# A change to a kernel

A Trainium2 kernel in raw Bass. Each change is traced through the code before it is run; then its result is given, and at the end why.

## The inputs

From the reference program:

~~~python
D_MODEL = 1024
BATCH = 1
SEQ = 256
DEPTH = 2
DA_HEADS = 4
DA_HEAD_DIM = 64
DA_WIDTH = DA_HEADS * 2 * DA_HEAD_DIM
CONV_CH = 512
CONV_WIDTH = 31
SB_HEADS = 8
SB_HEAD_DIM = 64
SB_WIDTH = SB_HEADS * SB_HEAD_DIM
N_BRANCH = 3
Q_BLOCK = 128
ROPE_THETA = 10000.0
MAX_POS_OFFSET = 1024
EPS = 1e-6
NEG_INF = -1e30
IN_SIZES = (DA_WIDTH, DA_WIDTH, DA_WIDTH, 2 * CONV_CH, SB_WIDTH, SB_WIDTH, SB_WIDTH, N_BRANCH * D_MODEL)
IN_COLS = sum(IN_SIZES)
IN_SPLITS = tuple(int(v) for v in np.cumsum(IN_SIZES)[:-1])
N_EXPERTS = 64
TOP_K = 8
N_GROUPS = 8
TOPK_GROUPS = 4
EXPERT_FF = 256
SHARED_FF = 256
ROUTED_SCALE = 2.5
EXPERT_BLOCK = 128
CTX_LEN = 256
GRID_W = 64
N_EVEN = (DEPTH + 1) // 2
N_ODD = DEPTH // 2
M_HEADS = 4
M_HEAD_DIM = D_MODEL // M_HEADS
M_WIDTH = M_HEADS * M_HEAD_DIM
M_CHUNK = 128
M_CONV = 3
P_WINDOWS = (2, 4, 8, 16)
P_GROUPS = len(P_WINDOWS)
P_GROUP_DIM = D_MODEL // P_GROUPS
P_WIDTH = P_GROUPS * P_GROUP_DIM
AB_WIDTH = M_WIDTH + P_WIDTH
def setup_inputs(seed=0):
    out = dict(first_inputs(seed))
    for name, value in second_inputs(seed + 1).items():
        if name != "x":
            out[name + "_2"] = value
    return out
def setup_inputs(seed=0):
    import zlib
    import numpy as np
    out = dict(_drawn_inputs(seed))
    spreads = {}
    factors = {'norm_mix_g': 4.078,
     'qn_g': 5.141,
     'kn_g': 6.735,
     'lam_q1': 4.167,
     'lam_k1': 6.063,
     'subln_g': 4.576,
     'b_dw': 5.315,
     'conv_ln_g': 6.273,
     'conv_ln_b': 8.0,
     'b_proj_b': 5.381,
     'g_pre_2': 3.778,
     'g_post_2': 7.163,
     'ab_mnorm_2': 22.421,
     'ab_pool_scale_2': 8.0,
     'c_sink_2': 64.0,
     'lam_q2': 2.858}
    for name, (base, spread) in spreads.items():
        noise = np.random.default_rng([zlib.crc32(name.encode()), seed]).standard_normal(out[name].shape)
        drawn = base * np.exp(spread * noise) if base else spread * noise
        out[name] = __import__('jax').numpy.asarray(drawn.astype(out[name].dtype))
    for name, factor in factors.items():
        out[name] = (out[name] * factor).astype(out[name].dtype)
    return out
~~~

## The kernel

This version passes the check below. Parts that the changes do not touch are left out, as marked.

~~~python
import itertools
import math
from contextlib import ExitStack
import numpy as np
import concourse.bass as bass
from concourse import mybir
F32 = mybir.dt.float32
F32R = mybir.dt.float32r
I32 = mybir.dt.int32
U32 = mybir.dt.uint32
ALU = mybir.AluOpType
ACT = mybir.ActivationFunctionType
AX = mybir.AxisListType.X
P = 128
D = 1024
NEG = -1.0e30
EPS = 1e-6
UNIT = 2048
UNITS = 11
LAYERS = 2
EXPERTS = 64
SLOTS = 64
MORE = 36
FIXED = 6
ALONE = 2
NARROW = 32
ORDER = (2, 2, 2, 2, 4, 4, 1, 2, 4, 2, 2, 2, 4, 2, 2, 4, 2, 2, 4, 1, 2, 4, 2, 2, 4)
# ... lines 28 to 30 left out
CONSTS_PASS = 20
FILL = [(n, g) for g in range(1, 4) for n in ("pin", "pgate")] + [(n, hd) for hd in range(4) for n in ("q", "k", "v", "o", "z")]
FILL_COL = {"pin": 5, "pgate": 6, "q": 0, "k": 1, "v": 2, "o": 3, "z": 4}
FILL_OF = range(13), range(13, 26)
FILL_PASS = dict(enumerate([p for p in range(2, 24) if ORDER[p] > 2 or p in (3, 7, 10, 13, 16, 22)][:13]))
FILL_PASS |= {13 + n: p for n, p in FILL_PASS.items()}
FILL_AT = [{FILL_PASS[n]: n for n in of} for of in FILL_OF]
# ... lines 38 to 47 left out
def passes():
    out, at = [], {1: FIXED, 2: FIXED + ALONE, 4: NARROW}
    for p, n in enumerate(ORDER):
        first = 2 * p
        if first >= FIXED:
            first = at[n]
# ... lines 54 to 56 left out
    assert sorted(r for of in out for r, _ in of) == list(range(EXPERTS))
    assert all(room_for(r) == c.stop - c.start for of in out for r, c in of)
    return out
PASS = passes()
CONST_COLS = {}
def make_consts():
    p = np.arange(P)
    cols = []
    at = [0]
# ... lines 66 to 73 left out
    half = np.zeros((P, P))
# ... lines 75 to 90 left out
    before = np.where(p[:, None] < p[None, :], 0.0, NEG)
# ... lines 92 to 128 left out
        self.sem, self.name, self.table, self.ps, self.n = sem, name, table, ps, 0
# ... lines 130 to 137 left out
    def also(self, *key):
        assert key not in self.table, key
        self.table[key] = (self.sem, self.n)
    def all(self):
        return self.sem, self.n
class Kit:
    def __init__(self, nc, ctx, I, consts, out):
        self.nc, self.ctx, self.I, self.consts, self.out = nc, ctx, I, consts, out
        self.te, self.ac, self.ve, self.gp, self.sp = nc.tensor, nc.scalar, nc.vector, nc.gpsimd, nc.sync
        self.ev, self.ps = {}, {}
        self.pe = Signal(self.sem("matmul_done"), "pe", self.ev, self.ps)
        self.act = Signal(self.sem("act_done"), "act", self.ev, self.ps)
# ... lines 150 to 160 left out
        self.rot, self.turn, self.te_seen = list(range(8)), 0, {}
        self.items, self.flat, self.after = [], {}, {}
# ... lines 163 to 168 left out
    def bank(self, *until, only=None):
        if only is None:
            only = self.rot[self.turn % len(self.rot)]
            self.turn += 1
        for key in self.until[only]:
            sem, value = yield key
            if self.te_seen.get(sem.name, 0) < value:
                self.te.wait_ge(sem, value)
                self.te_seen[sem.name] = value
        self.until[only] = until
        return self.banks[only]
    def plan(self, key, units, parts, place=None):
        self.items.append((key, units, parts, place))
# ... lines 182 to 185 left out
        if self.over or (self.need is not None and self.need not in K.ev):
# ... lines 187 to 193 left out
def run(K, programs, lasting=()):
# ... lines 195 to 201 left out
    assert not stuck, (stuck, [p.need for p in lasting])
# ... lines 203 to 213 left out
    for _ in range(n):
        yield PAUSE
def meet(K, eng, own, name, wait=True):
    K.ev[("end", name, own.name)] = own.all()
    if wait:
        for other in ("pe", "act", "dve", "pool"):
            sem, value = yield ("end", name, other)
            if value > 0 and not (other == "pe" and own.name == "pe"):
                eng.wait_ge(sem, value)
def products(te, o, pairs, first=True, last=True, lax=False):
    for i, (l, r) in enumerate(pairs):
        ins = te.matmul(o, l, r, start=(first and i == 0), stop=(last and i == len(pairs) - 1), skip_group_check=lax)
    return ins
class Arena:
    def __init__(self, K, at=0):
        self.K, self.at = K, at
# ... lines 230 to 239 left out
def memory(K):
    nc, ctx = K.nc, K.ctx
    late = CONST_COLS["band"][0]
    K.cst = K.sb("cst", [P, late + 2048])
    K.cst_place = K.cst[:, late:late + 2048]
    K.ring_t = K.sb("ring", [P, UNITS * UNIT])
    K.x_halves = K.sb("xT", [P, 2, 8, 256])
    K.xT = K.x_halves[:, 1]
    K.hT_at = nc.sbuf_base
    K.hT = K.sb("hT", [P, 4096])
    K.par = K.sb("par", [P, 938])
    K.by_rank = [K.sb("by_rank", [P, EXPERTS])[:, :].bitcast(I32)] * LAYERS
    K.ar_at = nc.sbuf_base
    K.ar = K.sb("ar", [P, AR_COLS])
    K.banks = [ctx.enter_context(nc.psum_tensor(f"ps{i}", [P, 512], F32)) for i in range(8)]
    K.wdw = [K.sb(f"wdw{l}", [P, 124]) for l in range(LAYERS)]
    K.pmisc = K.sb("pmisc", [P, P])
    K.turns = K.sb("turns", [P, 512])
    K.cosT, K.sinT = K.turns[:, 0:256], K.turns[:, 256:512]
    K.turns_kept = nc.dram_tensor("turns_kept", (P, 512), F32).ap()
    K.hc_kept = nc.dram_tensor("hc_kept", (P, 2048), F32).ap()
    K.ctx_parts = nc.dram_tensor("ctx_parts", (P, 512 * len(FILL)), F32).ap()
    K.landed = [K.sem(f"ring_landed{i}") for i in range(2 * UNITS)]
    K.direct_kept = nc.dram_tensor("direct_kept", (8, D), F32).ap()
    K.s_direct, K.n_direct = [K.sem(f"direct_row_kept{n}") for n in range(3)], [0] * 3
    K.s_direct_col, K.n_direct_col = K.sem("direct_cols"), 0
    K.mod_kept = [nc.dram_tensor(f"mod_kept{i}", (8, D), F32).ap() for i in range(4)]
    K.s_more = [[K.sem(f"more_landed{l}{i}") for i in range(2)] for l in range(LAYERS)]
    K.more = [[Signal(K.sem(f"more_{n}{l}"), n, K.ev, K.ps) for n in ("pe", "act", "dve")] for l in range(LAYERS)]
    K.h = K.hT[:, 0:2048].rearrange("p (k t) -> p k t", k=8)
    K.merged = K.hT[:, 2048:4096].rearrange("p (k t) -> p k t", k=8)
    K.ident, K.ones = C(K, "ident"), C(K, "ones")
    at = [0]
    def col(n):
        a = K.par[:, at[0]:at[0] + n]
        at[0] += n
        assert at[0] <= 938
        return a
    K.craw = col(24).rearrange("p (c k) -> p c k", c=3)
    K.cact = col(24).rearrange("p (c k) -> p c k", c=3)
    K.bmod = [col(48).rearrange("p (j k) -> p j k", j=6) for _ in range(LAYERS)]
    K.bmod2 = [col(24).rearrange("p (j k) -> p j k", j=3) for _ in range(2)]
    K.gmix, K.gffn, K.gpre, K.gpost = [[col(8) for _ in range(2)] for _ in range(4)]
    K.brow = [col(64) for _ in range(LAYERS)]
    K.bgate, K.sink = col(4), col(16)
    K.mods = [col(48).rearrange("p (c j k) -> p c j k", c=1, j=6) for _ in range(LAYERS)]
    K.mods2 = [col(48).rearrange("p (c j k) -> p c j k", c=2, j=3) for _ in range(2)]
    K.neglam, K.sublnS = [[col(1) for _ in range(LAYERS)] for _ in range(2)]
    K.lams, K.lexp = col(4), col(4)
    K.amix, K.affn = [[col(8) for _ in range(LAYERS)] for _ in range(2)]
    K.sc2, K.gt2 = [[col(16).rearrange("p (s k) -> p s k", s=2) for _ in range(2)] for _ in range(2)]
    K.e_x, K.t_x = [[col(MORE)] * LAYERS for _ in range(2)]
    K.e_int = [col(1).bitcast(I32) for _ in range(LAYERS)]
    K.n_int = [col(1).bitcast(I32) for _ in range(LAYERS)]
    K.ctx_st = col(4)
def C(K, name):
    o, n = CONST_COLS[name]
# ... lines 297 to 318 stand in the diff
    def cols(key, w, c0, n, units):
        src = w.rearrange("(p k) n -> p k n", k=8)[:, :, c0:c0 + n]
        K.plan(key, units, [(lambda f: k_major(f, n), src)])
    def gate(l, b, after=((), ())):
        for q in range(2):
            cols(("in", l, 4 + b, q), I["w_in"][l], (4 + b) * D + q * 512, 512, 2)
            direct(l, after[q])
    def direct(l, ns):
        for _, j_l, j, q in direct_items(l, ns):
            cols(("mod", j_l, j, q), I["w_mod"][j_l], j * D + q * 512, 512, 2)
    def half(key, w, q):
        src = w.rearrange("(k p) n -> p k n", k=8)[:, 4 * q:4 * q + 4, :]
        K.plan(key, 2, [(lambda f: k_major(f, D, 4), src)])
    def rows(key, w, k, units):
        src = w.rearrange("(c p) n -> p c n", c=k)
        K.plan(key, units, [(lambda f: k_major(f, src.shape[2], k), src)])
    def shared(l):
# ... lines 336 to 381 stand in the diff
    abw = I["ab_w_in_2"][0]
    def mod(name, l, j):
        for q in range(2):
            cols((name, l, j, q), I["w_mod" if name == "mod" else "w_mod_2"][l], j * D + q * 512, 512, 2)
    for j in (1, 0):
        mod("mod", 0, j)
    for l in range(LAYERS):
        for key in early_at(l, "norm"):
            mod(*key)
        for b, after in ((1, ("va", "ua")), (2, ("ug", "qc")), (0, (None, "qk")), (3, (None, "vc"))):
            for q in range(2):
                cols(("in", l, b, q), I["w_in"][l], b * D + q * 512, 512, 2)
                for key in early_at(l, after[q]):
                    mod(*key)
        if l == 0:
            K.plan(("ctx",), 1, [(lambda f: f.rearrange("p (i d) -> p i d", i=2),
                                  I["ctx_2"][0].rearrange("(i p) d -> p i d", p=P))], (K.cst_place, []))
        gate(l, 0, ((0,), (1,)))
        gate(l, 1, ((2,), (3,)))
        for b, n in enumerate(("w_proj_a", "w_proj_b", "w_proj_c")):
# ... lines 402 to 406 left out
        for q in range(2):
            half(("out", l, q), I["w_out"][l], q)
        cols(("router", l), I["w_router"][l], 0, EXPERTS, 1)
        shared(l)
        if l == 1:
            K.plan(("hc",), 1, [(lambda f: f, K.hc_kept)],
                   (K.hc.rearrange("p k t -> p (k t)"), [("merged", 1, 0, 7), ("hc_kept",)]))
        experts(l)
    cols(("gates",), abw, 7 * D, 16, 1)
    for g in range(4):
        if g > 0:
            ctx_parts(("ctx_pool", g), FILL.index(("pin", g)), 2)
        cols(("pin", g), abw, 5 * D + g * 256, 256, 1)
        cols(("pgate", g), abw, 6 * D + g * 256, 256, 1)
        if g == 1:
            rows(("poolw",), I["ab_pool_w_2"][0].rearrange("g c d -> (g c) d"), 8, 1)
    for h in range(4):
        for n, b in (("q", 0), ("k", 1), ("v", 2), ("o", 3), ("z", 4)):
            if n in ("q", "v"):
                ctx_parts(("ctx_qk" if n == "q" else "ctx_head", h), FILL.index((n, h)), 2 if n == "q" else 3)
            cols((n, h), abw, b * D + h * 256, 256, 1)
    for j in (1, 0):
        rows(("about", j), I["ab_w_out_2"][0, j * D:(j + 1) * D, :], 8, 4)
    cw = I["c_w_in_2"][0]
    for j in range(4):
        cols(("cq", j), cw, j * 256, 256, 1)
# ... lines 433 to 439 stand in the diff
        under = [x for x in live if x[0] < pos + units and pos < x[1]]
        live = [x for x in live if x not in under] + [(pos, pos + units, key)]
        K.flat[key] = K.ring_t[:, pos * UNIT:(pos + units) * UNIT]
        K.loads.append((key, [("used", *x[2]) for x in under] + K.after.get(key, []), [(dst(K.flat[key]), src) for dst, src in parts]))
# ... lines 444 to 461 stand in the diff
def sp_program(K):
    sp, landed = K.sp, K.landed
    sp.dma_start(K.cst[:, 0:FIRST], K.consts[:, 0:FIRST]).then_inc(K.s_first, 16)
    sp.dma_start(K.xin, K.I["x"][0].rearrange("(i p) d -> p i d", p=P)).then_inc(K.s_x, 16)
    sp.dma_start(K.bmod[0], K.I["b_mod"][0].rearrange("(j p k) -> p j k", j=6, k=8)).then_inc(K.s_part, 16)
# ... lines 467 to 480 stand in the diff
        K.ev[("ring", *key)] = (landed[k], counts[k])
    for i in range(2):
        for q in range(2):
# ... lines 484 to 487 left out
def start_memory(K):
    arena = Arena(K, 10360)
    K.rows, K.lamrow, K.posi = arena(3, P), arena(8, 64), arena(256)
    K.posf, K.ang, K.rn, K.wrap = [arena(256) for _ in range(4)]
    K.rt0 = arena(2, 1024)
    K.xin = K.hT[:, 0:2048].rearrange("p (i d) -> p i d", i=2)
    I = K.I
    K.misc, at = [], 0
    K.misc_rows = []
    def row(key, src):
        nonlocal at
        n = src.shape[0]
        K.misc_rows.append((K.rows[at:at + n, 2, 0:src.shape[1]], src))
        K.misc.append((key, at, n))
# ... lines 502 to 514 left out
    K.n_rows = at
    K.PM = {k: K.pmisc[:, o:o + n] for k, o, n in K.misc}
def act_params(K):
    ac, I = K.ac, K.I
# ... lines 519 to 523 left out
    I = K.I
    K.gp.wait_ge(*(yield ("ring", "mod", 0, 0, 1)))
    def load(dst, src, slow=False):
        K.gp.dma_start(dst, src, allow_slow_non_contiguous=slow).then_inc(K.s_par, 16)
# ... lines 528 to 531 left out
    for dst, src in K.misc_rows:
# ... lines 533 to 551 left out
def late_consts(K):
    late = CONST_COLS["band"][0]
    K.gp.wait_ge(*(yield ("used", *K.where[1]["consts"][:1], 1, K.where[1]["consts"][1])))
    K.gp.dma_start(K.cst[:, late:K.consts.shape[1]], K.consts[:, late:]).then_inc(K.s_late, 16)
def pe_keep_busy(K, b, n):
    for _ in range(n):
        K.te.matmul(b[:, 0:256], K.ident, K.cst[:, 0:256], start=True, stop=True)
def pe_mod_rows(K, name, l, j, col, only=None, busy=0):
    te = K.te
# ... lines 561 to 576 left out
    te = K.te
# ... lines 578 to 593 left out
def direct_items(l, ns=range(8)):
    items = [(*key, q) for key in direct_parts(l) for q in range(2)]
# ... lines 596 to 608 left out
    for key in early_at(l, place):
        yield from pe_mod(K, l, key)
def act_mod(K, l, keys):
    for key in keys:
# ... lines 613 to 617 left out
def act_mod_row(K, l, n):
    parts = early_parts(l)
    for q in range(2):
        K.ac.wait_ge(*(yield ("mod_ps", *parts[n], q)))
        if q == 0 and n >= 2:
            K.ac.wait_ge(*(yield ("mod_kept", *parts[n - 2])))
        K.ac.activation(K.rt1[n % 2][:, q * 512:(q + 1) * 512], K.ps[("mod_ps", *parts[n], q)][:, :],
                        ACT.Copy).then_inc(*K.act("mod_row", *parts[n], q))
        yield PAUSE
def pool_mods(K, l, n0, n1):
    gp, parts = K.gp, early_parts(l)
    for n in range(n0, min(n1, len(parts))):
        key = parts[n]
# ... lines 631 to 633 left out
        if n >= 4:
            gp.wait_ge(*(yield ("mod_col", *parts[n - 4])))
# ... lines 636 to 642 left out
    ve = K.ve
# ... lines 644 to 659 left out
    ve = K.ve
# ... lines 661 to 672 left out
def pe_direct(K, l, ns, only=None):
    te = K.te
# ... lines 675 to 692 left out
def pool_direct(K, l, ns):
    gp = K.gp
    for item in direct_items(l, ns):
        _, q_l, j, q = item
# ... lines 697 to 703 left out
        if q == 1:
            for half in range(2):
                gp.wait_ge(*K.ev["direct_kept", *item[:3], half])
# ... lines 707 to 711 left out
def dve_direct_bias(K, keys):
    for key in keys:
        _, q_l, j = key
        K.ve.wait_ge(*(yield ("direct_col", *key)))
        part = K.mods[q_l][:, 0, j, :]
        K.ve.tensor_tensor(part, part, K.bmod[q_l][:, j, :], ALU.add).then_inc(*K.dve("mod", *key))
# ... lines 718 to 731 left out
def act_ctx_sums(K):
    ac, st = K.ac, K.ctx_st
# ... lines 734 to 738 left out
    ac.activation(st[:, 2:4], st[:, 0:2], ACT.Ln, bias=C(K, "eps"), scale=1.0 / D).then_inc(*K.act())
# ... lines 740 to 747 left out
def pe_ctx(K):
    K.te.wait_ge(*(yield ("ctx_normed",)))
    for n in range(4):
# ... lines 751 to 755 left out
        ins.then_inc(*K.pe("ctx_turned", n, ps=b))
def act_ctx(K):
    ac = K.ac
    ac.wait_ge(*(yield ("ctx_scale",)))
    ac.wait_ge(*(yield ("merged", 0, 0, 7)))
    for n in range(4):
        ac.wait_ge(*(yield ("ctx_turned", n)))
# ... lines 763 to 772 left out
    te = K.te
# ... lines 774 to 780 left out
def act_start(K):
    ac = K.ac
    ac.wait_ge(K.s_c, 48)
    ac.activation(K.cact, K.craw, ACT.Silu).then_inc(*K.act("cact"))
# ... lines 785 to 790 left out
def dve_mod_first(K, j):
    part = K.mods[0][:, 0, j, :]
    for n in range(2):
        K.ve.wait_ge(*(yield ("mod_turned", j, n)))
        src = K.ps["mod_turned", j, n][:, :].rearrange("p (k g r) -> p k g r", k=4, g=4)[:, :, :, 0]
        K.ve.tensor_reduce(part[:, 4 * n:4 * n + 4], src, AX, ALU.add).then_inc(*K.dve())
    K.ve.wait_ge(*K.dve.all())
    K.ve.tensor_tensor(part, part, K.bmod[0][:, j, :], ALU.add).then_inc(*K.dve("mod", "mod", 0, j))
# ... lines 799 to 802 left out
    te = K.te
# ... lines 804 to 812 left out
    ac = K.ac
# ... lines 814 to 821 left out
def dve_tables(K):
    ve, own = K.ve, K.dve.all
# ... lines 824 to 829 left out
    two_pi, magic, half = 2.0 * math.pi, 1.5 * 2.0 ** 23, 3.1415925
# ... lines 831 to 843 left out
    ve.tensor_scalar(ang, ang, half, -half, ALU.min, ALU.max).then_inc(*K.dve("sin_arg"))
# ... lines 845 to 851 left out
    ve.tensor_scalar(rn, rn, half, -half, ALU.min, ALU.max).then_inc(*K.dve("cos_arg"))
# ... lines 853 to 866 left out
def act_norm_sum(K, tag, c0, n, sq, r, before, table=True):
    ac = K.ac
# ... lines 869 to 872 left out
        for key in before(k):
# ... lines 874 to 876 left out
    ac.activation(r, K.ps["norm_sum", tag][:, 0:n], ACT.Ln, bias=C(K, "eps"), scale=1.0 / D).then_inc(*K.act())
    ac.wait_ge(*K.act.all())
    ac.activation(r, r, ACT.Exp, scale=-0.5).then_inc(*K.act("rstd", tag))
# ... lines 880 to 886 left out
def act_norm(K, tag, c0, n, h, shift, sq, r, before, table=True):
# ... lines 888 to 894 left out
        ins = K.te.matmul(b[:, 0:n], K.ones, sq[:, k, :], start=(k == 0), stop=(k == 7))
    ins.then_inc(*K.pe("norm_sum", tag, ps=b))
def dve_norm(K, tag, c0, n, h, scale, r):
    ve = K.ve
# ... lines 899 to 905 left out
def dve_scale(K, dst, part, gain):
    K.ve.scalar_tensor_tensor(dst, part, 1.0, gain, ALU.add, ALU.mult).then_inc(*K.dve())
def layer_memory(K):
    arena = Arena(K)
    K.sq8, K.r1 = arena(8, 256), arena(256)
# ... lines 911 to 1376 left out
def pe_beside(K, l):
    te, h, turn = K.te, K.h, itertools.cycle((5, 4))
# ... lines 1379 to 1519 left out
def moe_memory(K):
# ... lines 1521 to 1532 left out
    assert arena.at <= keep + 2048
    arena = Arena(K, -(-keep // 8) * 8)
    K.x_b = arena(8, 256)
    first = arena.at
    K.f_s, K.wT, K.o_hi, K.o_lo = arena(2, 256), arena(2, 256), arena(1024), arena(1024)
    exact = K.nc.alloc_sbuf_tensor_at("exact_parts", [P, 3072], F32R, offset=K.ar_at + 4 * first)
# ... lines 1539 to 1542 left out
    K.u_b, K.g_b, K.t_b = u_g[:, 0:256], u_g[:, 256:512], arena(256)
# ... lines 1544 to 1547 left out
    K.wbuf = [arena(2, 2048) for _ in range(2)]
# ... lines 1549 to 1553 left out
    K.ctx_raw = K.cst_place.rearrange("p (i d) -> p i d", i=2)
# ... lines 1555 to 1557 left out
    K.key_row, K.perm = K.more_one[:, 0, :], K.more_one[:, 1, :]
    at = [0]
    def take(n):
        at[0] += n
# ... lines 1562 to 1571 stand in the diff
    w = k_major(K.flat["router", l], EXPERTS)
    rb = yield from K.bank(("logits", l), only=7)
    te.wait_ge(*(yield ("ring", "router", l)))
    for kk in range(8):
        te.wait_ge(*(yield ("h", ("ffn", l), kk, 0)))
# ... lines 1577 to 1583 stand in the diff
        products(te, b[:, 0:256], [(w[:, 0, kk, j * P:(j + 1) * P], h[:, kk, :]) for kk in range(8)])
        if j == 0:
            rb = yield from K.bank(("scores", l), only=6)
            te.wait_ge(*(yield ("logits", l)))
# ... lines 1588 to 1592 left out
    K.pe.also("used", "up", l, EXPERTS)
# ... lines 1594 to 1606 left out
    w2 = k_major(K.flat["down", l, EXPERTS], D, 2)
    te.wait_ge(*(yield ("ring", "down", l, EXPERTS)))
    te.wait_ge(*(yield ("shared_g", l, 1)))
    for n in range(4):
        i, q = divmod(n, 2)
        yb = yield from K.bank(only=n)
        for j in range(2):
            ins = te.matmul(yb[:, :], K.gs[:, j, i * P:(i + 1) * P], w2[:, j, q * 512:(q + 1) * 512], start=(j == 0),
# ... lines 1615 to 1648 left out
def act_moe_start(K, l):
# ... lines 1650 to 1657 left out
    for j in range(2):
        ac.wait_ge(*(yield ("shared_up", l, j)))
        ac.activation(K.ss[:, j, :], K.ps["shared_up", l, j][:, 0:256], ACT.Silu).then_inc(*K.act("shared_silu", l, j))
# ... lines 1661 to 1769 left out
def in_pair(p, cols=slice(0, P)):
    at = p % 2 * P
    return slice(at + cols.start, at + cols.stop)
def pe_slots(K, l, p, b, at):
    te, s = K.te, K.f_r.bitcast(F32)
    tok_w = K.tok_w if p < FIXED // 2 else K.tok_w_r
    te.wait_ge(*(yield ("select", l, p)))
    for r, cols in PASS[p]:
        for i in range(2):
            ins = te.matmul(b[cols, at:at + 2], s[:, i, in_pair(p, cols)], tok_w[:, i, r, :], start=(i == 0), stop=(i == 1))
    K.ps["slot_ps", l, p] = b[:, at:at + 2]
    return ins
def pe_selected(K, l, a, parts=range(4)):
    te = K.te
    for n in parts:
# ... lines 1785 to 1790 left out
        for k in (2 * n, 2 * n + 1):
            o, pairs = b[:, k % 2 * 256:k % 2 * 256 + 256], []
            for i in range(2):
                for part in (K.hx_hi_r, K.hx_lo_r):
                    pairs.append((part[:, i, k * P:(k + 1) * P], K.f_r[:, i, :]))
            ins = products(te, o, pairs)
        ins.then_inc(*K.pe("x_ps", l, a, n, ps=b))
def pe_up(K, l, p):
    te = K.te
    b = yield from K.bank(("g", l, p))
# ... lines 1801 to 1815 stand in the diff
    te = K.te
    b = yield from K.bank(("t", l, p), *(("slot", l, n) for n in next_slots(p)))
    for n in next_slots(p):
        ins = yield from pe_slots(K, l, n, b, 256 + 2 * (n - p))
        ins.then_inc(*K.pe("slot_ps", l, n))
    te.wait_ge(*(yield ("g", l, p)))
    for j in range(2):
        ins = te.transpose(b[:, j * P:(j + 1) * P], K.g_b[:, j::2], K.ident)
    ins.then_inc(*K.pe("turned", l, p, ps=b))
# ... lines 1825 to 1831 stand in the diff
            te.wait_ge(*(yield ("t", l, p)))
        for j in range(2):
            for r, cols in PASS[p]:
                ins = te.matmul(b[cols, :], K.t_b[:, j * P + cols.start:j * P + cols.stop], weights_down(K, l, r, j, q),
# ... lines 1836 to 1842 stand in the diff
    for q in range(2):
        te.wait_ge(*(yield ("o_lo", l, p, q)))
        for i in range(2):
            for part in (K.o_hi_r, K.o_lo_r):
                ins = te.matmul(K.banks[2 * i + q][:, :], K.wT_r[:, p % 2, i * P:(i + 1) * P],
                                part[:, q * 512:(q + 1) * 512], start=False, stop=False, skip_group_check=True)
    ins.then_inc(*K.pe("scattered", l, p))
def pe_fill(K, l, n):
    te, (name, _) = K.te, FILL[n]
    w = k_major(K.flat["fill", l, n], 256)
    b = yield from K.bank(("ctx_part", n))
    te.wait_ge(*(yield ("ring", "fill", l, n)))
    if n == FILL_OF[l][0]:
# ... lines 1856 to 1861 left out
    K.pe.also("used", "fill", l, n)
# ... lines 1863 to 1884 left out
def pe_experts(K, l):
    for p in range(PASSES):
# ... lines 1887 to 1894 left out
        if a is not None:
            yield from pe_selected(K, l, a, range(ahead))
        yield from pe_turn(K, l, p)
        if p in FILL_AT[l] and not late:
            yield from pe_fill(K, l, FILL_AT[l][p])
# ... lines 1900 to 1903 left out
        if a is not None:
            yield from pe_selected(K, l, a, range(ahead, 4))
        if p in FILL_AT[l] and late:
            yield from pe_fill(K, l, FILL_AT[l][p])
        yield from pe_down(K, l, p)
    yield from pe_scatter(K, l, PASSES - 1)
    K.rot, K.turn = list(range(8)), 0
    K.until = [(("y", l, 1, b % 2),) if b < 4 else (("res", l, 2 * b - 7),) for b in range(8)]
def act_experts(K, l):
    ac = K.ac
    def selected(a):
        for n in (0, 2):
            ac.wait_ge(*(yield ("x_ps", l, a, n)))
            ac.activation(K.x_b[:, 2 * n:2 * n + 2, :], K.ps["x_ps", l, a, n][:, :].rearrange("p (k s) -> p k s", k=2),
                          ACT.Copy).then_inc(*K.act("x", l, a, n))
    yield from selected(0)
    ac.wait_ge(*(yield ("lists_ps", l)))
# ... lines 1921 to 1930 stand in the diff
        if p % 2 == 1 and p + 1 < PASSES:
            yield from selected(p // 2 + 1)
        if p in FILL_AT[l] and late:
            yield from act_fill(K, FILL_AT[l][p])
        ac.wait_ge(*(yield ("slot", l, p)))
        for q in range(2):
            ac.wait_ge(*(yield ("down", l, p, q)))
            if p > 0 and q == 0:
                ac.wait_ge(*(yield ("scattered", l, p - 1)))
            ac.activation(K.o_hi_r[:, q * 512:(q + 1) * 512], K.ps["down", l, p, q][:, :], ACT.Copy,
                          scale=K.slot[:, p, 1:2]).then_inc(*K.act("o_hi", l, p, q))
def dve_select(K, l, p):
    ve, s = K.ve, K.f_r
    posm = K.posm if p < FIXED // 2 else K.posm_r
# ... lines 1945 to 1947 left out
    for r, cols in PASS[p]:
        for i in range(2):
            ve.tensor_scalar(s[:, i, in_pair(p, cols)], C(K, "iota")[:, 0:cols.stop - cols.start],
                             posm[:, i, r:r + 1], None, ALU.is_equal).then_inc(*K.dve())
    K.dve.also("select", l, p)
def dve_slots(K, l, p):
    K.ve.wait_ge(*(yield ("slot_ps", l, p)))
    K.ve.tensor_copy(K.slot[:, p, :], K.ps["slot_ps", l, p]).then_inc(*K.dve("slot", l, p))
def choose(K, dve, lists, x0, s):
# ... lines 1957 to 1959 left out
    posm, mk, e_x, t_x = lists
# ... lines 1961 to 1976 left out
def dve_listing(K, l):
# ... lines 1978 to 1980 left out
    found, first, none, t2 = [K.listed[0:MORE, n, 0:1] for n in range(2)] + [K.listed[0:MORE, n, 1:2] for n in range(2)]
# ... lines 1982 to 2004 left out
    ve.tensor_scalar(found, found, float(EXPERTS - 1), None, ALU.min).then_inc(*K.dve())
    ve.tensor_reduce(first, over, AX, ALU.add).then_inc(*K.dve())
    yield PAUSE
    ve.wait_ge(*own())
    ve.tensor_tensor(first, row, first, ALU.subtract).then_inc(*K.dve())
    ve.tensor_scalar(over, C(K, "iota")[0:MORE, 0:EXPERTS], found, None, ALU.is_equal).then_inc(*K.dve())
    ve.wait_ge(*own())
    ve.tensor_scalar(first, first, 1.0, float(SLOTS), ALU.add, ALU.mult).then_inc(*K.dve())
    ve.tensor_tensor(over, over, K.order[0:MORE, :], ALU.mult).then_inc(*K.dve())
    ve.wait_ge(*own())
    ve.tensor_tensor(first, first, none, ALU.add).then_inc(*K.dve())
# ... lines 2016 to 2019 left out
    for at, room in ((FIXED, SLOTS), (FIXED + ALONE, -SLOTS), (NARROW, -SLOTS // 2)):
# ... lines 2021 to 2023 left out
        ve.tensor_tensor(first, first, t2, ALU.add).then_inc(*K.dve())
# ... lines 2025 to 2032 left out
def dve_experts(K, l):
    ve = K.ve
    def selected(a):
        for n in (1, 3):
            ve.wait_ge(*(yield ("x_ps", l, a, n)))
            ve.tensor_copy(K.x_b[:, 2 * n:2 * n + 2, :],
# ... lines 2039 to 2044 left out
    yield from selected(0)
    yield from dve_select(K, l, 2)
    yield from dve_ranked(K, l)
    yield from dve_select(K, l, 3)
# ... lines 2049 to 2057 stand in the diff
        ve.tensor_scalar(K.wT_r[:, p % 2, :], C(K, "token_row"), K.slot[:, p, 0:1], None,
                         ALU.is_equal).then_inc(*K.dve("w_turned", l, p))
        ve.wait_ge(*(yield ("turned", l, p)))
        if p > 0:
            ve.wait_ge(*(yield ("down", l, p - 1, 1)))
# ... lines 2063 to 2072 left out
        for q in range(2):
# ... lines 2074 to 2077 left out
            ve.scalar_tensor_tensor(K.o_lo_r[:, cols], K.ps["down", l, p, q][:, :], K.slot[:, p, 1:2],
                                    K.o_hi_r[:, cols].bitcast(F32), ALU.mult, ALU.subtract).then_inc(*K.dve("o_lo", l, p, q))
def pool_experts(K, l):
# ... lines 2081 to 2086 left out
    for n in FILL_OF[l]:
        if late and FILL_PASS[n] >= CONSTS_PASS:
# ... lines 2089 to 2094 left out
    if l == 0:
        gp.wait_ge(K.s_parts, 16 * len(FILL_OF[0]))
# ... lines 2097 to 2099 left out
def sp_beyond(K, l, x):
    sp = K.sp
    experts = [sp.value_load(K.e_int[l][x + u:x + u + 1, 0:1], min_val=0, max_val=EXPERTS - 1) for u in range(2)]
    for u in range(2):
        for m, n in enumerate(("w1", "w3")):
            sp.dma_start(K.wbuf[u][:, m, :], expert_weights(K, l, experts[u], n, 8)).then_inc(K.s_more[l][u], 16)
        K.ev["b_up_landed", l, x, u] = (K.s_more[l][u], 48 * (x // 2) + 32)
    sp.wait_ge(*(yield ("b_up", l, x)))
    for u in range(2):
        sp.dma_start(K.wbuf[u][:, 0, :], expert_weights(K, l, experts[u], "w2", 2)).then_inc(K.s_more[l][u], 16)
# ... lines 2110 to 2128 left out
def pe_beyond(K, l, x):
# ... lines 2130 to 2157 left out
    for q, bank in enumerate((o0, o1)):
        for j in range(2):
            for u in range(2):
                w2 = k_major(K.wbuf[u][:, 0, :], D, 2)
# ... lines 2162 to 2170 left out
def act_beyond(K, l, x):
# ... lines 2172 to 2177 left out
    ac.activation(K.u_b, g1[:, 0:256], ACT.Silu).then_inc(*act("b_silu", l, x))
    ac.wait_ge(*(yield ("b_down", l, x, 0)))
    ac.activation(K.o_hi[:, 0:512], o0[:, :], ACT.Copy).then_inc(*act("b_o", l, x, 0))
def dve_beyond(K, l, x):
# ... lines 2182 to 2186 left out
    ve.tensor_copy(K.slot[:, PASSES, :], g0[:, 0:2]).then_inc(*dve("b_slot", l, x))
# ... lines 2188 to 2191 left out
    ve.tensor_copy(K.x_b[:, 4:8, 0:P], o0[:, :].rearrange("p (k s) -> p k s", k=4)).then_inc(*dve("b_x", l, x, 1))
    ve.wait_ge(*(yield ("b_silu", l, x)))
    ve.tensor_tensor(K.g_b, K.u_b, g1[:, 256:512], ALU.mult).then_inc(*dve("b_g", l, x))
# ... lines 2195 to 2219 left out
def second_memory(K):
# ... lines 2221 to 2253 left out
    flat = K.x_halves.rearrange("p s k t -> p (s k t)")
# ... lines 2255 to 2419 left out
def act_pools(K):
# ... lines 2421 to 2424 left out
    for g in range(4):
# ... lines 2426 to 2442 left out
        for c in range(2):
            ac.wait_ge(*(yield ("pgate_ps", g, c)))
            if g > 0:
                ac.wait_ge(*(yield ("yp", g - 1, c)))
                ac.activation(K.pool_gate[c][:, 0:256], K.flat["ctx_pool", g][:, 512 + c * 256:768 + c * 256],
                              ACT.Silu).then_inc(*K.act())
                ac.activation(K.pool_gate[c][:, 256:512], K.ps["pgate_ps", g, c][:, 256:512],
                              ACT.Silu).then_inc(*K.act("pool_gate", g, c))
                if c == 1:
                    K.act.also("used", "ctx_pool", g)
            else:
                ac.activation(K.pool_gate[c], K.ps["pgate_ps", g, c][:, :], ACT.Silu).then_inc(*K.act("pool_gate", g, c))
# ... lines 2455 to 2533 left out
def decayed(K, d, i, t0, t1):
    tile, first = K.Cd[d][i]
# ... lines 2536 to 2639 left out
def act_heads(K):
# ... lines 2641 to 2643 left out
    for hd in range(4):
        ac.wait_ge(*(yield ("ring", "ctx_qk", hd)))
        for n in ("q", "k"):
            for c in range(2):
# ... lines 2648 to 2654 left out
                ac.activation(K.upad[:, 0, 1:257], K.flat["ctx_qk", hd][:, at:at + 256], ACT.Copy).then_inc(*K.act())
# ... lines 2656 to 2689 left out
        for q in range(2):
            ac.activation(K.zT[:, q, 0:256], ctx[:, 1024 + q * 256:1280 + q * 256], ACT.Silu).then_inc(*K.act())
            ac.wait_ge(*(yield ("z_ps", hd, q)))
            ac.activation(K.zT[:, q, 256:512], K.ps["z_ps", hd, q][:, 256:512], ACT.Silu).then_inc(*K.act("z_gate", hd, q))
# ... lines 2694 to 2781 left out
def pe_about_half(K, t, j):
    y, w = (K.ym, K.yp)[j], k_major(K.flat["about", j], D)
    for q in range(2):
# ... lines 2785 to 2788 left out
        ins = products(K.te, b[:, :], [(y[:, c, of_about(t)], w[:, c, q * 512:(q + 1) * 512]) for c in range(8)],
                       first=(j == 1), last=(j == 0), lax=True)
# ... lines 2791 to 2819 left out
def act_about_norm(K, t):
# ... lines 2821 to 2826 left out
    ac.activation(st[:, 3:4], st[:, 2:3], ACT.Ln, bias=C(K, "eps"), scale=1.0 / D).then_inc(*K.act())
    ac.wait_ge(*K.act.all())
    ac.activation(st[:, 3:4], st[:, 3:4], ACT.Exp, scale=-0.5).then_inc(*K.act("ab_rstd", t))
def act_next_norm(K, t):
# ... lines 2831 to 2836 left out
    ac.activation(st[:, 5:6], st[:, 4:5], ACT.Ln, bias=C(K, "eps"), scale=1.0 / D).then_inc(*K.act())
# ... lines 2838 to 3164 left out
def act_output(K, i):
# ... lines 3166 to 3173 left out
    ac.activation(an[:, 3:4], an[:, 1:2], ACT.Ln, bias=an[:, 2:3], scale=1.0 / D).then_inc(*K.act())
# ... lines 3175 to 3281 left out
def kernel(**inputs):
# ... lines 3283 to 3292 left out
    consts = nc.dram_tensor("in_table", table.shape, F32, kind="ExternalInput").ap()
# ... lines 3294 to 3297 left out
~~~

## The check

Each version is built for the chip and then run in the instruction-level simulator with its race detector on. The run must end, and the outputs must be finite and agree with the reference within bounds. A version can fail by a data race, a semaphore race, a deadlock, NaN or inf, wrong values, a read of memory that it has not written, or a refusal by the build. The simulator fills memory that was never written with NaN and refuses most reads of bytes that still belong to an earlier tile.

## Change 1, to the kernel above

~~~diff
--- before.py
+++ after.py
@@ -297,22 +297,34 @@
     return K.cst[:, o:o + n]
 def k_major(flat, n, k=8):
     return flat[:, 0:k * n].rearrange("p (k n) -> p k n", k=k)
+NOTHING, THIRD, OUT, ROUTER, SHARED_UP, SHARED_DOWN = -12, -10, -8, -6, -4, -2
+RING_HELD = [{1: NOTHING, 2: THIRD, 3: THIRD, 4: OUT, 5: OUT, 6: OUT, 7: OUT, 8: ROUTER, 9: SHARED_UP, 10: SHARED_UP,
+              0: SHARED_DOWN},
+             {10: NOTHING, 8: THIRD, 9: THIRD, 0: OUT, 1: OUT, 2: OUT, 3: OUT, 4: ROUTER, 5: SHARED_UP, 6: SHARED_UP,
+              7: SHARED_DOWN}]
+def in_turn(l):
+    out = []
+    for p, of in enumerate(PASS):
+        out += [(p, p + 0.3, "w1", r) for r, _ in of]
+        out += [(p + 0.3, p + 0.45, "w3", r) for r, _ in of]
+        if p in FILL_AT[l]:
+            out.append((p + 0.5, p + 0.65, "fill", FILL_AT[l][p]))
+        out += [(p + 0.7, p + 1, "w2", r) for r, _ in of]
+    return out
 def places(l):
-    up = {("wide", 0): (-1, None), ("wide", 1): (-1, None), **{("slot", n): (-1, None) for n in range(3)}}
-    down = {("consts", 0): (-1, None), ("last", 0): (-1, None), **{("half", u): (-1, None) for u in range(4)}}
+    free = {("consts", 0): (NOTHING, None), **{("wide", n): (THIRD, None) for n in range(4)},
+            **{("ring", u): (held, None) for u, held in RING_HELD[l].items()}}
     out = {}
-    for p, of in enumerate(PASS):
-        if l == 1 and p == CONSTS_PASS:
-            del down["consts", 0]
-        fill = [FILL_AT[l][p]] if p in FILL_AT[l] else []
-        for name, free, of in (("up", up, [r for r, _ in of]), ("down", down, [r for r, _ in of]), ("fill", down, fill)):
-            for r in of:
-                place = min(free, key=lambda k: free[k][0])
-                assert free[place][0] < p
-                out[name, r] = place, free[place][1]
-                free[place] = p, (name, r)
-                if place[0] == "consts":
-                    out["consts"] = name, r
+    for start, end, name, r in in_turn(l):
+        if l == 1 and start >= CONSTS_PASS:
+            free.pop(("consts", 0), None)
+        place = min(free, key=lambda k: free[k][0])
+        assert free[place][0] < start
+        out[name, r] = place, free[place][1]
+        free[place] = end, (name, r)
+        if place[0] == "consts":
+            out["consts"] = name, r
+    out["next"] = min(range(UNITS - 1), key=lambda u: max(free["ring", u][0], free["ring", u + 1][0]))
     return out
 def ring_plan(K):
     I = K.I
@@ -336,46 +348,26 @@
         K.plan(("up", l, EXPERTS), 2, [(lambda f: f[:, 0:UNIT], I["ws1"][l].rearrange("(p k) f -> p (k f)", k=8)),
                                        (lambda f: f[:, UNIT:2 * UNIT], I["ws3"][l].rearrange("(p k) f -> p (k f)", k=8))])
         K.plan(("down", l, EXPERTS), 1, [(lambda f: k_major(f, D, 2), I["ws2"][l].rearrange("(j p) n -> p j n", j=2))])
-    def views(name, kind, u):
-        if kind == "wide":
-            return K.wbuf[u].rearrange("p m n -> p (m n)")
-        return K.cst_place
-    def in_turn(l):
-        pass_of = {r: p for p, of in enumerate(PASS) for r, _ in of}
-        def place_free(name, r):
-            last = K.where[l][name, r][1]
-            if last is None:
-                return -1
-            return FILL_PASS[last[1]] + 0.8 if last[0] == "fill" else pass_of[last[1]] + (0.4 if last[0] == "up" else 1)
-        def turn(name, r):
-            at = FILL_PASS[r] + 0.5 if name == "fill" else pass_of[r] + (0.6 if name == "down" else 0)
-            return 0.6 * place_free(name, r) + 0.4 * at
-        lists = [[(turn(name, r), name, r) for r in of] for name, of in (
-            ("up", pass_of), ("down", pass_of), ("fill", FILL_OF[l]))]
-        while any(lists):
-            yield min((a for a in lists if a), key=lambda a: a[0][0]).pop(0)[1:]
     def experts(l):
         where = K.where[l]
         wide = [("proj_ps", l, 2, 7)], [("proj_ps", l, 2, 7), ("direct_kept", *direct_items(l)[-1])]
         wide[1].append(("mod", *early_parts(l)[-1]))
         kind, r = K.where[0]["consts"]
-        first = {"wide": wide, "consts": [("used", kind, 0, r)] if l else [("ctx_turned", 3)]}
-        for name, r in in_turn(l):
-            (kind, u), before = where[name, r]
-            if name == "up":
-                parts = [(lambda f: f[:, 0:UNIT], ("w1", 8)), (lambda f: f[:, UNIT:2 * UNIT], ("w3", 8))]
-            elif name == "fill":
+        consts = [("used", kind, 0, r)] if l else [("ctx_turned", 3)]
+        for _, _, name, r in in_turn(l):
+            (kind, u), last = where[name, r]
+            if name == "fill":
                 n, g = FILL[r]
                 src = abw.rearrange("(p k) n -> p k n", k=8)[:, :, FILL_COL[n] * D + g * 256:FILL_COL[n] * D + g * 256 + 256]
-                parts = [(lambda f: k_major(f, 256), src)]
+                part = (lambda f: k_major(f, 256)), src
             else:
-                parts = [(lambda f: f[:, 0:UNIT], ("w2", 2))]
-            if kind in ("slot", "half", "last"):
+                part = (lambda f: f[:, 0:UNIT]), (name, 2 if name == "w2" else 8)
+            if kind == "ring":
                 place = kind, u
             else:
-                start = first[kind][u] if kind == "wide" else first[kind]
-                place = views(name, kind, u), [("used", before[0], l, before[1])] if before else start
-            K.plan((name, l, r), len(parts), parts, place)
+                place = K.cst_place if kind == "consts" else K.wbuf[u // 2][:, u % 2, :]
+                place = place, [("used", last[0], l, last[1])] if last else wide[u // 2] if kind == "wide" else consts
+            K.plan((name, l, r), 1, [part], place)
     def ctx_parts(key, first, n):
         K.after[key] = [("ctx_parts_kept",)]
         K.plan(key, 1, [(lambda f: f[:, 0:n * 512], K.ctx_parts[:, first * 512:(first + n) * 512])])
@@ -433,7 +425,7 @@
     cols(("ckv",), cw, D, 512, 2)
     cols(("cz",), cw, D + 512, D, 4)
     rows(("cout",), I["c_w_out_2"][0], 8, 4)
-    pos, live, base = 0, [], None
+    pos, live = 0, []
     K.loads = []
     def ring(key, pos, units, parts):
         nonlocal live
@@ -444,18 +436,13 @@
         return pos + units
     for key, units, parts, place in K.items:
         if place is None:
-            pos, base = ring(key, pos if pos + units <= UNITS else 0, units, parts), None
+            pos = ring(key, pos if pos + units <= UNITS else 0, units, parts)
         elif not isinstance(place[0], str):
             K.flat[key] = place[0]
             K.loads.append((key, place[1], [(dst(place[0]), src) for dst, src in parts]))
-        elif place[0] == "slot":
-            base = (pos + 1) // 2 if base is None else base
-            pos = ring(key, 2 * ((base + place[1]) % 5), units, parts)
-        elif place[0] == "half":
-            base = (pos + 1) // 2 if base is None else base
-            ring(key, 2 * ((base + 4 - place[1] // 2) % 5) + place[1] % 2, units, parts)
         else:
-            ring(key, UNITS - 1, units, parts)
+            ring(key, place[1], units, parts)
+            pos = K.where[key[1]]["next"]
 def expert_weights(K, l, e, name, k):
     w = K.I[name][l][bass.ds(e, 1), :, :]
     return w.rearrange("a (p k) f -> p (a k f)", k=k)
@@ -467,14 +454,14 @@
     sp.dma_start(K.gmix[0], by_feature(K.I["norm_mix_g"][0])).then_inc(K.s_part, 16)
     counts, expert = [0] * len(landed), {}
     for n, (key, under, parts) in enumerate(K.loads):
-        if key[0] in ("up", "down") and FIXED <= key[2] < EXPERTS and key[1:] not in expert:
+        if key[0] in ("w1", "w3", "w2") and key[2] >= FIXED and key[1:] not in expert:
             sp.wait_ge(*(yield ("ranked", key[1])))
             expert[key[1:]] = sp.value_load(K.by_rank[key[1]][0:1, key[2]:key[2] + 1], min_val=0, max_val=EXPERTS - 1)
         for event in under:
             sp.wait_ge(*(yield event))
         k = n % len(landed)
         for dst, src in parts:
-            if key[0] in ("up", "down") and key[2] < EXPERTS:
+            if key[0] in ("w1", "w3", "w2"):
                 src = expert_weights(K, key[1], expert.get(key[1:], key[2]), *src)
             sp.dma_start(dst, src).then_inc(landed[k], 16)
             counts[k] += 16
@@ -1562,10 +1549,8 @@
         return room[:, at[0] - n:at[0]]
     K.nb, K.t1, K.upto = take(1), take(1), take(64)
     K.se, K.nrow, K.over = take(P).rearrange("p (a e) -> p a e", a=2), take(64), take(64)
-def weights_up(K, l, e):
-    return K.flat["up", l, e][:, 0:2 * UNIT].rearrange("p (m k f) -> p m k f", m=2, k=8)
-def weights_down(K, l, e, j, q):
-    return k_major(K.flat["down", l, e], D, 2)[:, j, q * 512:(q + 1) * 512]
+def weights_down(K, l, r, j, q):
+    return k_major(K.flat["w2", l, r], D, 2)[:, j, q * 512:(q + 1) * 512]
 def pe_moe_start(K, l):
     te, h = K.te, K.h
     yield from pe_norm(K, ("ffn", l), 256, K.sq8)
@@ -1577,7 +1562,7 @@
         ins = te.matmul(rb[0:64, 0:256], w[:, kk, :], h[:, kk, :], start=(kk == 0), stop=(kk == 7))
     ins.then_inc(*K.pe("logits_ps", l, ps=rb))
     K.pe.also("used", "router", l)
-    w = weights_up(K, l, EXPERTS)
+    w = K.flat["up", l, EXPERTS][:, 0:2 * UNIT].rearrange("p (m k f) -> p m k f", m=2, k=8)
     te.wait_ge(*(yield ("ring", "up", l, EXPERTS)))
     for j, bank in enumerate((4, 5)):
         b = yield from K.bank(("shared_g", l, j), only=bank)
@@ -1801,15 +1786,17 @@
     if p % 2 == 0:
         for n in (2, 3):
             te.wait_ge(*(yield ("x", l, p // 2, n)))
-    for r, _ in PASS[p]:
-        te.wait_ge(*(yield ("ring", "up", l, r)))
-    for kk in range(8):
-        for r, cols in PASS[p]:
-            ins = te.matmul(b[cols, :], K.x_b[:, kk, in_pair(p, cols)], weights_up(K, l, r)[:, :, kk, :], start=(kk == 0),
-                            stop=(kk == 7))
-    ins.then_inc(*K.pe("up", l, p, ps=b))
-    for r, _ in PASS[p]:
-        K.pe.also("used", "up", l, r)
+    for m, name in enumerate(("w1", "w3")):
+        for r, _ in PASS[p]:
+            te.wait_ge(*(yield ("ring", name, l, r)))
+        w = {r: k_major(K.flat[name, l, r], 256) for r, _ in PASS[p]}
+        for kk in range(8):
+            for r, cols in PASS[p]:
+                ins = te.matmul(b[cols, m * 256:(m + 1) * 256], K.x_b[:, kk, in_pair(p, cols)], w[r][:, kk, :],
+                                start=(kk == 0), stop=(kk == 7))
+        ins.then_inc(*K.pe(name, l, p, ps=b))
+        for r, _ in PASS[p]:
+            K.pe.also("used", name, l, r)
 def next_slots(p):
     return [n for n in (p + 2, p + 3) if p % 2 == 0 and n < PASSES]
 def pe_turn(K, l, p):
@@ -1825,7 +1812,7 @@
 def pe_down(K, l, p):
     te = K.te
     for r, _ in PASS[p]:
-        te.wait_ge(*(yield ("ring", "down", l, r)))
+        te.wait_ge(*(yield ("ring", "w2", l, r)))
     for q in range(2):
         b = yield from K.bank(("o_lo", l, p, q))
         if q == 0:
@@ -1836,7 +1823,7 @@
                                 start=(j == 0), stop=(j == 1))
         ins.then_inc(*K.pe("down", l, p, q, ps=b))
     for r, _ in PASS[p]:
-        K.pe.also("used", "down", l, r)
+        K.pe.also("used", "w2", l, r)
 def pe_scatter(K, l, p):
     te = K.te
     te.wait_ge(*(yield ("w_turned", l, p)))
@@ -1921,10 +1908,10 @@
     ac.activation(K.turned_lists[0:64], K.ps["lists_ps", l][0:64, :].rearrange("p (a n) -> p a n", a=4),
                   ACT.Copy).then_inc(*K.act("lists_turned", l))
     for p in range(PASSES):
-        ac.wait_ge(*(yield ("up", l, p)))
+        ac.wait_ge(*(yield ("w1", l, p)))
         if p > 0:
             ac.wait_ge(*(yield ("g", l, p - 1)))
-        ac.activation(K.u_b, K.ps["up", l, p][:, 0:256], ACT.Silu).then_inc(*K.act("silu", l, p))
+        ac.activation(K.u_b, K.ps["w1", l, p][:, 0:256], ACT.Silu).then_inc(*K.act("silu", l, p))
         late = len(PASS[p]) == 4 and p % 2 == 1 and p + 1 < PASSES
         if p in FILL_AT[l] and not late:
             yield from act_fill(K, FILL_AT[l][p])
@@ -2049,9 +2036,10 @@
     listing = dve_listing(K, l)
     for p in range(PASSES):
         ve.wait_ge(*(yield ("silu", l, p)))
+        ve.wait_ge(*(yield ("w3", l, p)))
         if p > 0:
             ve.wait_ge(*(yield ("turned", l, p - 1)))
-        ve.tensor_tensor(K.g_b, K.u_b, K.ps["up", l, p][:, 256:512], ALU.mult).then_inc(*K.dve("g", l, p))
+        ve.tensor_tensor(K.g_b, K.u_b, K.ps["w3", l, p][:, 256:512], ALU.mult).then_inc(*K.dve("g", l, p))
         if p >= 2:
             ve.wait_ge(*(yield ("scattered", l, p - 2)))
         ve.wait_ge(*K.ev["slot", l, p])
~~~

### Trace

1. The hunks in order.
- `places`: one pool of 16 one-unit places (consts, four halves of `wbuf`, 11 ring units) replaces pairs and halves. `in_turn(l)` fixes load order and gives start and end times. `out["next"]` is new.
- `ring_plan`/`experts`: keys `("w1"|"w3"|"w2", l, r)` replace `up`/`down`, one 2048-column part each.
- Ring placement: `ring(key, place[1], ...)`, then `pos = K.where[key[1]]["next"]`.
- `sp_program`: key tests renamed.
- `weights_up` is removed, and the shared expert's view is written inline.
- `pe_up`: w1 into `b[cols, 0:256]`, increment; then w3 into `b[cols, 256:512]` of the same bank, increment.
- `pe_down`: names. `act_experts`: Silu waits for `("w1", l, p)`. `dve_experts`: adds a wait for `("w3", l, p)`.

2. Does the assert in `places` hold? The heaviest stretch is passes 4 and 5, four experts each. At start 5, the four w2 places of pass 4 end at 5, which is not `< 5`; the other 12 ended by 4.65. Four go to w1. At 5.3, eight others plus the four w2 places are free for w3. At 5.7, w2 may reuse places that ended at 5.3. From `CONSTS_PASS` in layer 1 there are 15 places, still enough. The assert holds.

3. Can SP and PE block each other? SP loads pass 0 as w1 r0 (consts), w1 r1 (ring 1 in layer 0), w3 r0 and r1 (wide 0 and 1), w2 r0 and r1 (wide 2 and 3). PE consumes w1, w3, fill, w2 in that order. Every reused place has an end below the new start, so the awaited `used` belongs to an item earlier in both orders. A fill ends at 0.65; whether late or not, it is called before `pe_down`, and w2 starts at 0.7. The last passes keep that order.

4. The first consts load waits `("ctx_turned", 3)`, now before pass 0's w1 instead of before its w2. The call site of `pe_ctx` is left out. It needs `("ctx_normed",)`, and its results are consumed after `("merged", 0, 0, 7)`. No printed line makes it need pass 0. Layer 1's consts load waits for layer 0's last occupant through `("used", kind, 0, r)`, a key `pe_up` or `pe_down` or `pe_fill` sets.

5. Ring overlaps: `ring` computes `under` from real positions, so a wrong `RING_HELD` entry would change choice only, not safety. Both tables name units 0 to 10 exactly once. `next` is at most 9, and a two-unit item fits at 9 to 10, then wraps.

6. Landing semaphores: 22 of them, one 16 per expert load. Load n+22 shares with load n. Only 16 places exist, so load n+22 has waited for a `used` of something at or after n in PE order, which follows PE's wait for n. At the turn into layer 1 the two-unit loads wrap on the sixth. The counts are not mixed.

7. Shapes: `K.wbuf[u // 2][:, u % 2, :]` is [128, 2048]. w1 and w3 are 8·256, w2 is 2·1024, a fill is 8·256: all 2048. `expert_weights(..., name, k)` receives the names `w1`, `w3`, `w2`, which `I` has. Shared keys `up`/`down` with `EXPERTS` carry plain sources and no longer enter the expert branch.

8. Is `x_b` overwritten while w3 still reads it? ACT's `selected(a)` waits `("x_ps", l, a, n)`. The call of `pe_up` is among left-out lines ahead of the printed `pe_selected`. The Trainium skill's TensorE page says matmuls complete in program order, so that increment follows the w3 matmuls.

9. Accumulation flags: w3 at kk=0 has `start=True`, which by the skill's PSUM page clears written bits over the whole bank × the quadrants. The w1 sums are finished, so their data stays. Four experts take 32 rows, one quadrant each; two take 64 rows, two quadrants each. No open group loses its bits.

10. Does anything keep ACT off the bank while w3 is being written? PE at pass 0: w1 is 8·2 = 16 matmuls into `b[:, 0:256]`, the last carrying `K.pe("w1", l, 0, ps=b)`. PE then waits only for `("ring", "w3", l, r)` and issues 16 more into `b[:, 256:512]`. ACT waits `("w1", l, 0)` and runs `ac.activation(K.u_b, K.ps["w1", l, p][:, 0:256], ACT.Silu)`. No PE wait names `silu`, and no ACT wait names `w3`. `K.bank(("g", l, p))` protects only the next user of the bank.

11. The bank is [128, 512] F32, exactly one 2 KiB bank. PE's write and ACT's read cover all four quadrants, with disjoint columns. The skill's PSUM page states that a TensorE write and a ScalarE read on one bank × quadrant collide even at disjoint columns, with an error raised and wrong data read. In the version before, `then_inc(*K.pe("up", l, p, ps=b))` came after both halves, so ACT started on a quiet bank.

12. Is the overlap real in time? With w3 resident, PE goes straight on; ACT starts on the last w1 completion. At pass 4, 8·4 = 32 w3 matmuls follow; at pass 24, again 32. A late w3 load could separate them, but that is not an order.

13. Is DVE in the same position? It waits `silu` and then `("w3", l, p)`, so its read of columns 256 to 511 follows both engines. In `pe_turn` the slots and the transposes also share a bank, but the `dve_slots` call site is left out, so nothing is concluded there.

14. Weighing: placement, load order, semaphore counts and shapes close. The open fault is the unordered ACT read of the w1 half against PE's w3 writes in the same bank and quadrants, from pass 0 of layer 0. By bytes the halves are disjoint, so a detector looking only at bytes would let it through with correct values; one that treats banks as the unit reports it. The forecast is a PSUM bank conflict.

Verdict before the run: it fails with a data race (chance of passing: 40 in 100).

### Result

The version failed with a data race.

~~~text
PsumBankConflict: PSUM bank conflict (core 0): Activation READ(ps7) and the earlier PE WRITE(ps7) both use PSUM bank 7, partitions 0-31, and nothing orders them: the earlier instruction is PE instruction #1059 and engine Activation is only synchronized with PE instructions through #1050.
Prior Instruction I-3080 :  PE Matmult out=[dt.float32@ps7_set+256:[[512, 64], [1, 256]]] in=[dt.float32@ar_set+9171:[[16339, 128], [1, 256]], dt.float32@ar_set+2176:[[16339, 128], [1, 64]]] start_tensor_calc=False stop_tensor_calc=False tile_size=(128, 64) tile_position=(0, 0) 
Current Instruction I-3095 : ACT Activation wait:S[matmul_done]>=193 out=[dt.float32@ar_set+6272:[[16339, 128], [1, 256]]] in=[dt.float32@ps7_set:[[512, 128], [1, 256]], 0, 1, 0] func=ActivationFunctionType.Silu  update:S[act_done]++1
~~~

## Trying a fix

Steps 10 and 11 found this fault. Activation waits `matmul_done` >= 193, which covers PE only through #1050, and reads `ps7` from column 0; PE #1059 writes `ps7_set+256`. The repair tried here holds Silu back until `("w3", l, p)`.

~~~diff
--- before.py
+++ after.py
@@ -1909,5 +1909,5 @@
                   ACT.Copy).then_inc(*K.act("lists_turned", l))
     for p in range(PASSES):
-        ac.wait_ge(*(yield ("w1", l, p)))
+        ac.wait_ge(*(yield ("w3", l, p)))
         if p > 0:
             ac.wait_ge(*(yield ("g", l, p - 1)))
~~~

PE finishes matmuls in order, so the w3 count covers both halves of the bank before ACT reads. No printed wait of `pe_up` names the `silu` of its own pass, so no cycle should arise, and no count or space changes. The one-unit loads and early releases stay. What remains is a fault hidden later: a landing semaphore, a reused place, or the turn into the next layer. That risk looks small. Chance of passing: 82 in 100.

The patched version passed the check.

The run confirms that holding Silu until `("w3", l, p)` clears the conflict and leaves no deadlock or wrong value; the patched version was not run on a chip. The patch cures the fault, giving up Silu's overlap with the w3 products. DVE's own `w3` wait becomes redundant.

## Why change 1 failed

The deciding rule, from the message and from the Trainium skill's PSUM page, is that accesses conflict by bank and quadrant, not by byte. Before the change, the one `up` increment followed both halves, so ACT met a finished bank. On a chip the harm would come whenever the two overlap in time: a TensorE write against a ScalarE read there raises `PSUM_COLLISION`, and the read mostly returns wrong data.

The trace in hindsight. The forecast was right. Step 10 decided it, finding no `silu` wait in PE and no `w3` wait in ACT, and step 11 supplied the bank rule. The count of 16 w3 products at pass 0 stands, as do 32 at passes 4 and 24.

Step 6's "the two-unit loads wrap on the sixth" is unsupported: it holds from position 0, but loading resumes at `K.where[key[1]]["next"]`, which was never computed. Step 7's "no longer enter the expert branch" is wrong about the old code: `key[2] < EXPERTS` already kept the shared keys out of it. Steps 3, 4 and 8 lean on left-out lines for where `pe_up` and `pe_ctx` are called.

Step 14 left open whether the detector works by bytes or by banks; the message settles it: banks. The patched version keeps the new `places`, load order and semaphore use, and its pass shows no fault in them in the simulator.

To carry over. When one completion signal for a PSUM bank is split into two so that a reader can start early, check whether the remaining matmuls still write that same bank and quadrants; disjoint columns do not separate the accesses of two engines.
